# Modulated norm, projections, SSD scan, two attention branches, output projection

A Trainium2 kernel in Tile, and a series of changes to it. Each change is traced through the code, then its result is given.

The kernel normalises and modulates `x`, splits the result into `h_hi` and `h_lo`, and forms every projection on TensorE from three products of split operands, accumulated in PSUM banks. A convolution and a chunked scan run in two groups from `bpool`, while the `fill` iterator advances other projections once per chunk; a loop over eight head pairs in `apool` then computes scores, maxima and values. Branch results, gates, value blocks, row sums and reciprocals pass through DRAM tiles, and `branch_rows` reads the branch results, gates and reciprocals back for the output projection. Semaphores are generated from the recorded accesses of each tile: a read waits for the write before it, a write waits for the reads before it, and a slot is given out again only after every access of its old tile.

## The inputs

The reference program's inputs, by name, type and shape:

~~~text
x: float32 [1, 1024, 1024]
c: float32 [1, 1024]
ada_w: float32 [1, 1024, 3072]
ada_b: float32 [1, 3072]
pre_norm_w: float32 [1, 1024]
post_norm_w: float32 [1, 1024]
w_in: float32 [1, 1024, 5904]
conv_w: float32 [1, 4, 1536]
conv_b: float32 [1, 1536]
dt_bias: float32 [1, 16]
a_log: float32 [1, 16]
d_skip: float32 [1, 16]
ssm_norm_w: float32 [1, 1024]
sinks: float32 [1, 8]
w_out: float32 [1, 2048, 1024]
~~~

## The kernel

This version passes the check below.

~~~python
import math
from contextlib import ExitStack
import numpy as np
import concourse.bass as bass
import concourse.tile as tile
from concourse import bacc, bass_isa, mybir
from concourse.bass_utils import run_bass_kernel_spmd
from concourse.masks import make_identity
from concourse._compat import with_exitstack
F32 = mybir.dt.float32
F32R = mybir.dt.float32r
AF = mybir.ActivationFunctionType
ALU = mybir.AluOpType
PSUM = bass.MemoryType.PSUM
DRAM = bass.MemoryType.DRAM
P = 128
SEQ = 1024
DM = 1024
NT = SEQ // P
KT = DM // P
IN_COLS = 5904
QA, KA, VA, ZA = 0, 512, 1024, 1536
ZB, XS, BB, CB, DT = 2048, 3072, 4096, 4352, 4608
QC, ZC, KC, VC = 4624, 5136, 5648, 5776
NEG = -1.0e30
EPS = 1e-6
BLK = 192
NEAR_W, CLS_W = 256, 384
def shape_constants():
    p = np.arange(P)[:, None]
    d = np.arange(NEAR_W)[None, :] - p
    near = np.where((d >= 0) & (d <= 128), 0.0, NEG)
    mult = ((d >= 0) & (d <= 128)).astype(np.int64) + ((d >= 0) & (d <= 512) & (d % 4 == 0))
    cls = np.where(mult > 0, 8.0 * np.log(np.maximum(mult, 1)), NEG)
    tri = np.where(d[:, :P] >= 0, 1.0, 0.0)
    return np.concatenate([near, cls[:, :P], cls, tri], axis=1).astype(np.float32)
def fap(ap, off, dims):
    return bass.AP(tensor=ap.tensor, offset=ap.offset + off, ap=[list(ap.ap[0])] + [list(d) for d in dims])
def f32(ap):
    return ap.bitcast(F32)
@with_exitstack
def trunk_kernel(ctx: ExitStack, tc, x, c, ada_w, ada_b, pre_w, post_w, w_in, conv_w, conv_b,
                 dt_bias, a_log, d_skip, ssm_w, sinks, w_out, consts, out):
    nc = tc.nc
    pe, act, dve, pool = nc.tensor, nc.scalar, nc.vector, nc.gpsimd
    const = ctx.enter_context(tc.tile_pool(name="const", bufs=1))
    dram = ctx.enter_context(tc.tile_pool(name="dram", bufs=1, space=DRAM))
    pp = ctx.enter_context(tc.tile_pool(name="pp", bufs=4, space=PSUM))
    pa = ctx.enter_context(tc.tile_pool(name="pa", bufs=2, space=PSUM))
    def bank(tag="s"):
        if tag == "pp":
            t = pp.tile([P, 512], F32, tag="pp", name="pp")
        else:
            t = pa.tile([P, 512], F32, tag=tag, name="pa_" + tag)
        return t
    ident = const.tile([P, P], F32, name="ident")
    make_identity(nc, ident)
    ones = const.tile([P, P], F32, name="ones")
    dve.memset(ones, 1.0)
    zeros = const.tile([P, P], F32, name="zeros")
    dve.memset(zeros, 0.0)
    mhalf = const.tile([P, 1], F32, name="mhalf")
    dve.memset(mhalf, -0.5)
    tri = const.tile([P, P], F32, name="tri")
    y_dram = [dram.tile([P, SEQ], F32, name=f"y_dram{i}") for i in range(16)]
    z_dram = [dram.tile([P, SEQ], F32, name=f"z_dram{i}") for i in range(8)]
    v_dram = dram.tile([SEQ, 6 * BLK], F32, name="v_dram")
    l_dram = [dram.tile([2, SEQ], F32, name=f"l_dram{i}") for i in range(8)]
    m_dram = [dram.tile([2, SEQ], F32, name=f"m_dram{i}") for i in range(4)]
    r_dram = [dram.tile([2, SEQ], F32, name=f"r_dram{i}") for i in range(8)]
    ss_dram = [dram.tile([1, SEQ], F32, name=f"ss_dram{i}") for i in range(2)]
    rs_dram = [dram.tile([1, SEQ], F32, name=f"rs_dram{i}") for i in range(2)]
    at_dram = dram.tile([P, P], F32, name="at_dram")
    hpool_cm = tc.tile_pool(name="hpool", bufs=1)
    hpool = hpool_cm.__enter__()
    h_hi = [hpool.tile([P, SEQ], F32R, name=f"h_hi{i}") for i in range(KT)]
    h_lo = [hpool.tile([P, SEQ], F32R, name=f"h_lo{i}") for i in range(KT)]
    wpool_cm = tc.tile_pool(name="wpool", bufs=2)
    wpool = wpool_cm.__enter__()
    w_in_v = w_in[0].rearrange("(kt p) n -> p kt n", p=P)
    def load_w(col0, n):
        raw = wpool.tile([P, KT, P], F32, tag="w_raw", name="w_raw")
        hi = wpool.tile([P, KT, P], F32R, tag="w_hi", name="w_hi", bufs=3)
        lo = wpool.tile([P, KT, P], F32R, tag="w_lo", name="w_lo", bufs=3)
        nc.sync.dma_start(raw[:, :, :n], w_in_v[:, :, col0:col0 + n])
        act.copy(hi[:, :, :n], raw[:, :, :n])
        dve.tensor_tensor(lo[:, :, :n], raw[:, :, :n], f32(hi[:, :, :n]), op=ALU.subtract)
        return hi, lo
    def proj_step(ps, hi, lo, kt, halves=(0, 1)):
        for i, (w, h) in enumerate(((hi, h_hi), (hi, h_lo), (lo, h_hi))):
            for b in halves:
                pe.matmul(ps[b], w[:, kt, :], h[kt][:, b * 512:(b + 1) * 512],
                          start=(kt == 0 and i == 0), stop=(kt == KT - 1 and i == 2))
    def proj_t(col0):
        hi, lo = load_w(col0, P)
        ps = [bank("pp"), bank("pp")]
        for kt in range(KT):
            proj_step(ps, hi, lo, kt)
        return ps
    def proj_n(pieces, n, evac):
        tiles = []
        for k0 in range(0, KT, 3):
            nk = min(3, KT - k0)
            raw = wpool.tile([P, 3, 328], F32, tag="w_raw", name="wn_raw")
            o = 0
            for c0, m in pieces:
                nc.sync.dma_start(raw[:, :nk, o:o + m], w_in_v[:, k0:k0 + nk, c0:c0 + m])
                o += m
            hi = wpool.tile([P, 3, 328], F32R, tag="w_hi", name="wn_hi", bufs=3)
            act.copy(hi[:, :nk], raw[:, :nk])
            lo = wpool.tile([P, 3, 328], F32R, tag="w_lo", name="wn_lo", bufs=3)
            dve.tensor_tensor(lo[:, :nk], raw[:, :nk], f32(hi[:, :nk]), op=ALU.subtract)
            tiles.append((hi, lo))
        for tt in range(NT):
            ps = bank("pp")
            ts_ = slice(tt * P, (tt + 1) * P)
            for kt in range(KT):
                hi, lo = tiles[kt // 3]
                for i, (h, w) in enumerate(((h_hi, hi), (h_hi, lo), (h_lo, hi))):
                    pe.matmul(ps[:, :n], h[kt][:, ts_], w[:, kt % 3, :n],
                              start=(kt == 0 and i == 0), stop=(kt == KT - 1 and i == 2))
            evac(tt, ps)
            yield
    def row_bcast(ap, n):
        return bass.AP(tensor=ap.tensor, offset=ap.offset, ap=[[0, P], [1, n]])
    rows1 = const.tile([40, P], F32, name="rows1")
    nc.sync.dma_start(rows1[0:8, :], c.rearrange("o (t p) -> (o t) p", p=P))
    nc.gpsimd.dma_start(rows1[8:16, :], pre_w.rearrange("o (t p) -> (o t) p", p=P))
    nc.scalar.dma_start(rows1[16:40, :], ada_b.rearrange("o (t p) -> (o t) p", p=P))
    st_cm = tc.tile_pool(name="startup", bufs=1)
    st = st_cm.__enter__()
    x_v = x[0].rearrange("(tt p) d -> p tt d", p=P)
    x_sb = st.tile([P, NT, DM], F32, name="x_sb")
    ada_v = ada_w[0].rearrange("(kt p) n -> p kt n", p=P)
    def load_ada(j):
        t = st.tile([P, KT, 2, P], F32, tag="ada", name="ada_t", bufs=5)
        for part in range(2):
            nc.sync.dma_start(t[:, :, part, :], ada_v[:, :, part * DM + j * P:part * DM + (j + 1) * P])
        return t
    def load_x(tts):
        for tt in tts:
            nc.sync.dma_start(x_sb[:, tt, :], x_v[:, tt, :])
    first_cols = (BB, CB, XS)
    ada_t = [load_ada(0)]
    load_x(range(4))
    first_w = [load_w(first_cols[0], P)]
    ada_t.append(load_ada(1))
    first_w.append(load_w(first_cols[1], P))
    load_x(range(4, 8))
    for j in range(2, KT):
        ada_t.append(load_ada(j))
        if j == 3:
            first_w.append(load_w(first_cols[2], P))
    nc.sync.dma_start(tri, consts[:, NEAR_W + CLS_W:])
    rows2 = const.tile([68, P], F32, name="rows2")
    nc.sync.dma_start(rows2[0:48, :], conv_w[0].rearrange("k (t p) -> (k t) p", p=P))
    nc.sync.dma_start(rows2[48:60, :], conv_b.rearrange("o (t p) -> (o t) p", p=P))
    nc.sync.dma_start(rows2[60:68, :], ssm_w.rearrange("o (t p) -> (o t) p", p=P))
    dsk = const.tile([8, 2], F32, name="dsk")
    nc.sync.dma_start(dsk, d_skip.rearrange("o (t h) -> (o t) h", h=2))
    dtb = const.tile([P, 16], F32, name="dtb")
    nc.sync.dma_start(dtb, row_bcast(dt_bias, 16))
    aneg = const.tile([P, 16], F32, name="aneg")
    nc.sync.dma_start(aneg, row_bcast(a_log, 16))
    sink_b = const.tile([P, 8], F32, name="sink_b")
    nc.sync.dma_start(sink_b, row_bcast(sinks, 8))
    act.activation(mhalf[:, 0:1], mhalf[:, 0:1], AF.Copy)
    with tc.high_priority():
        ps_c = bank()
        pe.transpose(ps_c[:, :40], rows1, ident[:40, :40])
        cols1 = const.tile([P, 40], F32, name="cols1")
        dve.tensor_copy(cols1, ps_c[:, :40])
        c_th = st.tile([P, 8], F32, name="c_th")
        act.activation(c_th, cols1[:, 0:8], AF.Tanh, scale=0.5)
        dve.tensor_scalar(c_th, c_th, 1.0, 0.5, op0=ALU.add, op1=ALU.mult)
        c_act = const.tile([P, 8], F32, name="c_act")
        dve.tensor_tensor(c_act, c_th, cols1[:, 0:8], op=ALU.mult)
    pre_c = cols1[:, 8:16]
    shift_b = cols1[:, 16:24]
    scale_b1 = const.tile([P, 8], F32, name="scale_b1")
    dve.tensor_scalar(scale_b1, cols1[:, 24:32], 1.0, None, op0=ALU.add)
    ssq = st.tile([P, NT], F32, name="ssq")
    rstd = st.tile([P, NT], F32, name="rstd")
    def normalise(tt):
        sq_junk = st.tile([P, DM], F32, tag="sq_junk", name="sq_junk")
        act.activation(sq_junk, x_sb[:, tt, :], AF.Square, accum_out=ssq[:, tt:tt + 1])
        pool.tensor_scalar(rstd[:, tt:tt + 1], ssq[:, tt:tt + 1], 1.0 / DM, EPS, op0=ALU.mult, op1=ALU.add)
        pool.tensor_tensor(rstd[:, tt:tt + 1], rstd[:, tt:tt + 1], mhalf, op=ALU.pow)
        dve.tensor_scalar(x_sb[:, tt, :], x_sb[:, tt, :], rstd[:, tt:tt + 1], None, op0=ALU.mult)
    def modulation(j, n_pe=0):
        a_t = ada_t[j]
        acc = st.tile([P, 2 * P], F32, tag="ada_acc", name="ada_acc", bufs=2)
        dve.tensor_scalar(acc, a_t[:, 0], c_act[:, 0:1], None, op0=ALU.mult)
        for k in range(1, KT - n_pe):
            dve.scalar_tensor_tensor(acc, a_t[:, k], c_act[:, k:k + 1], acc, op0=ALU.mult, op1=ALU.add)
        ps_m = bank()
        for part in range(2):
            for k in range(KT - n_pe, KT):
                pe.matmul(ps_m[:, part:part + 1], a_t[:, k, part, :], c_act[:, k:k + 1],
                          start=(k == KT - n_pe), stop=False)
            pe.matmul(ps_m[:, part:part + 1], acc[:, part * P:(part + 1) * P], ones[:, 0:1],
                      start=(n_pe == 0), stop=True)
        sc = st.tile([P, 2], F32, tag="sc", name="sc", bufs=3)
        dve.tensor_scalar(sc[:, 0:1], ps_m[:, 0:1], shift_b[:, j:j + 1], None, op0=ALU.add)
        dve.tensor_scalar(sc[:, 1:2], ps_m[:, 1:2], scale_b1[:, j:j + 1], pre_c[:, j:j + 1],
                          op0=ALU.add, op1=ALU.mult)
        return sc
    def channels(j, b, sc):
        ps_t = bank()
        for i in range(4):
            pe.transpose(ps_t[:, i * P:(i + 1) * P], x_sb[:, b * 4 + i, j * P:(j + 1) * P], ident)
        hs = slice(b * 512, (b + 1) * 512)
        h_f = st.tile([P, 512], F32, tag="h_f", name="h_f", bufs=4)
        act.activation(h_hi[j][:, hs], ps_t, AF.Identity, bias=sc[:, 0:1], scale=sc[:, 1:2])
        act.activation(h_f, ps_t, AF.Identity, bias=sc[:, 0:1], scale=sc[:, 1:2])
        dve.tensor_tensor(h_lo[j][:, hs], h_f, f32(h_hi[j][:, hs]), op=ALU.subtract)
    first_ps = [[bank("pp"), bank("pp")], [bank("pp"), bank("pp")], [bank("o"), bank("o")]]
    def first_steps(j, halves, tiles):
        for n in tiles:
            proj_step(first_ps[n], *first_w[n], j, halves)
    scs = [modulation(0, 4)]
    for tt in range(4):
        normalise(tt)
    channels(0, 0, scs[0])
    scs.append(modulation(1, 4))
    first_steps(0, (0,), (0, 1))
    channels(1, 0, scs[1])
    for tt in range(4, 8):
        normalise(tt)
    channels(0, 1, scs[0])
    first_steps(1, (0,), (0, 1))
    channels(1, 1, scs[1])
    first_steps(0, (1,), (0, 1))
    for j in range(2, KT + 1):
        if j < KT:
            scs.append(modulation(j, 3 if j < 3 else 0))
            for b in range(2):
                channels(j, b, scs[j])
        if j == 2:
            first_steps(1, (1,), (0, 1))
        else:
            if j == 4:
                for k in range(3):
                    first_steps(k, (0, 1), (2,))
            first_steps(j - 1, (0, 1), (0, 1) if j < 4 else (0, 1, 2))
    st_cm.__exit__(None, None, None)
    bp_cm = tc.tile_pool(name="bpool", bufs=2)
    bp = bp_cm.__enter__()
    rows3 = bp.tile([8, P], F32, name="rows3", tag="rows3", bufs=1)
    dve.tensor_scalar(rows3.rearrange("t (h p) -> t h p", h=2), fap(dsk, 0, [[1, 2], [0, 64]]), 0.5, None,
                      op0=ALU.mult)
    ps_c = bank()
    pe.transpose(ps_c[:, 0:68], rows2, ident[:68, :68])
    pe.transpose(ps_c[:, 128:136], rows3, ident[:8, :8])
    cols2 = const.tile([P, 68], F32, name="cols2")
    act.copy(cols2, ps_c[:, 0:68])
    d_c = const.tile([P, 8], F32, name="d_c")
    act.copy(d_c, ps_c[:, 128:136])
    ssm_c = const.tile([P, 8], F32, name="ssm_c")
    dve.tensor_scalar(ssm_c, cols2[:, 60:68], 0.5, None, op0=ALU.mult)
    act.activation(aneg, aneg, AF.Exp)
    dve.tensor_scalar(aneg, aneg, -1.0, None, op0=ALU.mult)
    eps_c = const.tile([P, 1], F32, name="eps_c")
    dve.memset(eps_c, EPS)
    def conv_tile(ps, ct, dst):
        raw = bp.tile([P, SEQ + 4], F32, tag="conv_raw", name="conv_raw")
        acc = dst
        pool.memset(raw[:, 0:3], 0.0)
        for b in range(2):
            hs = slice(b * 512, (b + 1) * 512)
            act.copy(raw[:, 3 + b * 512:3 + (b + 1) * 512], ps[b])
            act.activation(acc[:, hs], ps[b], AF.Identity, bias=cols2[:, 48 + ct:49 + ct],
                           scale=cols2[:, 36 + ct:37 + ct])
        for k in (2, 1, 0):
            dve.scalar_tensor_tensor(acc, raw[:, k:k + SEQ], cols2[:, 12 * k + ct:12 * k + ct + 1], acc,
                                     op0=ALU.mult, op1=ALU.add)
        th = raw[:, 3:3 + SEQ]
        act.activation(th, acc, AF.Tanh, scale=0.5)
        dve.scalar_tensor_tensor(dst, th, 1.0, acc, op0=ALU.add, op1=ALU.mult)
    def gate_tile(pool_, tag, bufs, col0):
        ps = proj_t(col0)
        g = pool_.tile([P, SEQ], F32, tag=tag, name=tag, bufs=bufs)
        for b in range(2):
            hs = slice(b * 512, (b + 1) * 512)
            act.activation(g[:, hs], ps[b], AF.Tanh, scale=0.5)
            dve.scalar_tensor_tensor(g[:, hs], g[:, hs], 1.0, ps[b], op0=ALU.add, op1=ALU.mult)
        return g
    def conv_group(g, first=None):
        bt = bp.tile([P, SEQ], F32, tag="bc", name="bt", bufs=3)
        conv_tile(first[0] if first else proj_t(BB + g * P), 8 + g, bt)
        ct = bp.tile([P, SEQ], F32, tag="bc", name="ct", bufs=3)
        conv_tile(first[1] if first else proj_t(CB + g * P), 10 + g, ct)
        xs = []
        for i in range(4):
            xt = bp.tile([P, SEQ], F32, tag="xs", name="xs", bufs=5)
            conv_tile(first[2] if first and i == 0 else proj_t(XS + (4 * g + i) * P), 4 * g + i, xt)
            xs.append(xt)
        return bt, ct, xs
    grp0 = conv_group(0, first_ps)
    dt = const.tile([P, NT, 16], F32, name="dt")
    v_st1 = bp.tile([P, 632], F32, tag="v_st1", name="v_st1", bufs=1)
    pool.memset(v_st1, 1.0)
    def evac_n1(tt, ps):
        dve.tensor_copy(dt[:, tt, :], ps[:, 0:16])
        act.copy(fap(v_st1, 0, [[BLK, 2], [1, 64]]), fap(ps, 16, [[64, 2], [1, 64]]))
        act.copy(fap(v_st1, P, [[BLK, 2], [1, 64]]), fap(ps, 16, [[64, 2], [1, 64]]))
        act.copy(fap(v_st1, 2 * BLK, [[P, 2], [1, 64]]), fap(ps, 144, [[64, 2], [1, 64]]))
        act.copy(v_st1[:, 3 * BLK:3 * BLK + 56], ps[:, 272:328])
        nc.scalar.dma_start(v_dram[tt * P:(tt + 1) * P, 0:632], v_st1)
    for _ in proj_n([(DT, 16), (VC, P), (VA, 184)], 328, evac_n1):
        pass
    def small(name):
        t = bp.tile([P, NT, 16], F32, name=name, tag="sm_" + name, bufs=1)
        return t
    dve.tensor_tensor(dt, dt, fap(dtb, 0, [[0, NT], [1, 16]]), op=ALU.add)
    sp_u = small("sp_u")
    dve.scalar_tensor_tensor(sp_u, dt, -1.0, dt, op0=ALU.mult, op1=ALU.max)
    act.activation(sp_u, sp_u, AF.Exp, scale=-1.0)
    sp_z = small("sp_z")
    dve.tensor_scalar(sp_z, sp_u, 2.0, None, op0=ALU.add)
    dve.reciprocal(sp_z, sp_z)
    dve.tensor_tensor(sp_z, sp_z, sp_u, op=ALU.mult)
    sp_q = small("sp_q")
    dve.tensor_tensor(sp_q, sp_z, sp_z, op=ALU.mult)
    dve.tensor_scalar(sp_u, sp_q, 2.0 / 15.0, 2.0 / 13.0, op0=ALU.mult, op1=ALU.add)
    for n in (11, 9, 7, 5, 3, 1):
        dve.tensor_tensor(sp_u, sp_u, sp_q, op=ALU.mult)
        dve.tensor_scalar(sp_u, sp_u, 2.0 / n, None, op0=ALU.add)
    dve.tensor_tensor(sp_u, sp_u, sp_z, op=ALU.mult)
    dve.scalar_tensor_tensor(dt, dt, 0.0, sp_u, op0=ALU.max, op1=ALU.add)
    dta = small("dta")
    dve.tensor_tensor(dta, dt, fap(aneg, 0, [[0, NT], [1, 16]]), op=ALU.mult)
    dta_f = dta.rearrange("p t h -> p (t h)")
    acum = const.tile([P, NT, 16], F32, name="acum")
    acum_f = acum.rearrange("p t h -> p (t h)")
    ps_a = bank()
    pe.matmul(ps_a[:, 0:P], tri, dta_f, start=True, stop=True)
    act.copy(acum_f, ps_a[:, 0:P])
    ps_a2 = bank("o")
    pe.matmul(ps_a2[:, 0:P], ones, dta_f, start=True, stop=True)
    cd = const.tile([P, NT, 16], F32, name="cd")
    act.activation(cd.rearrange("p t h -> p (t h)"), ps_a2[:, 0:P], AF.Exp)
    dte = const.tile([P, NT, 16], F32, name="dte")
    dte_f = dte.rearrange("p t h -> p (t h)")
    dve.tensor_tensor(dte_f, ps_a2[:, 0:P], acum_f, op=ALU.subtract)
    act.activation(dte_f, dte_f, AF.Exp)
    dve.tensor_scalar(dt, dt, 0.125, None, op0=ALU.mult)
    dve.tensor_tensor(dte, dte, dt, op=ALU.mult)
    ps_a3 = bank()
    pe.transpose(ps_a3[:, 0:P], acum_f, ident)
    acum_t = bp.tile([P, P], F32, tag="acum_t", name="acum_t", bufs=1)
    act.copy(acum_t, ps_a3[:, 0:P])
    nc.sync.dma_start(at_dram, acum_t)
    def ssd_group(g, bt, ct, xs, fill):
        h0 = 8 * g
        bn = bp.tile([P, NT, P], F32, tag="bn", name="bn", bufs=1)
        for b in range(2):
            ps = bank()
            for i in range(4):
                pe.transpose(ps[:, i * P:(i + 1) * P], bt[:, (4 * b + i) * P:(4 * b + i + 1) * P], ident)
            act.copy(bn[:, 4 * b:4 * b + 4, :].rearrange("p t n -> p (t n)"), ps)
        h = bp.tile([P, 512], F32, tag="h", name="h", bufs=1)
        for ch in range(NT):
            cs = slice(ch * P, (ch + 1) * P)
            ab = bp.tile([P, 8, P], F32, tag="ab", name="ab", bufs=3)
            nc.sync.dma_start(ab.rearrange("p h l -> p (h l)"),
                              bass.AP(tensor=at_dram.tensor, offset=at_dram[ch * 16 + h0:ch * 16 + h0 + 1, :].offset,
                                      ap=[[0, P], [1, 8 * P]]))
            if ch:
                e = bp.tile([P, 4, P], F32, tag="e", name="e")
                for r in range(2):
                    act.activation(e[64 * r:64 * r + 64], fap(ab[64 * r:64 * r + 64], r * P, [[2 * P, 4], [1, P]]), AF.Exp)
            for i in range(8):
                dve.tensor_scalar(ab[:, i, :], ab[:, i, :], acum[:, ch, h0 + i:h0 + i + 1], 0.0,
                                  op0=ALU.subtract, op1=ALU.min)
            act.activation(ab, ab, AF.Exp)
            ps_g = bank()
            pe.matmul(ps_g[:, 0:P], bt[:, cs], ct[:, cs], start=True, stop=True)
            gm = bp.tile([P, P], F32, tag="gm", name="gm")
            dve.tensor_tensor(gm, ps_g[:, 0:P], tri, op=ALU.mult)
            dve.tensor_tensor(ab, ab, fap(gm, 0, [[0, 8], [1, P]]), op=ALU.mult)
            ps_x = bank("o")
            for i in range(4):
                pe.transpose(ps_x[:, i * P:(i + 1) * P], xs[i][:, cs], ident)
            ps_x8 = ps_x.rearrange("p (h d) -> p h d", h=8)
            xdt = bp.tile([P, 8, 64], F32, tag="xdt", name="xdt")
            dve.tensor_tensor(xdt, ps_x8, fap(dt, ch * 16 + h0, [[1, 8], [0, 64]]), op=ALU.mult)
            if ch < NT - 1:
                xde = bp.tile([P, 8, 64], F32, tag="xde", name="xde")
                dve.tensor_tensor(xde, ps_x8, fap(dte, ch * 16 + h0, [[1, 8], [0, 64]]), op=ALU.mult)
            ps_d = bank()
            for i in range(4):
                for r in range(2):
                    pe.matmul(ps_d[64 * r:64 * r + 64, i * P:(i + 1) * P], xdt[:, 2 * i + r, :], ab[:, 2 * i + r, :],
                              start=True, stop=True)
            if ch:
                ps_o = bank("o")
                for i in range(4):
                    pe.matmul(ps_o[:, i * P:(i + 1) * P], h[:, i * P:(i + 1) * P], ct[:, cs], start=True, stop=True)
                e_f = e.rearrange("p h l -> p (h l)")
                dve.tensor_tensor(e_f, ps_o, e_f, op=ALU.mult)
                dve.tensor_tensor(e_f, ps_d, e_f, op=ALU.add)
            for i in range(4):
                dve.scalar_tensor_tensor(xs[i][:, cs], xs[i][:, cs], d_c[:, 4 * g + i:4 * g + i + 1],
                                         e[:, i, :] if ch else ps_d[:, i * P:(i + 1) * P], op0=ALU.mult, op1=ALU.add)
            if ch < NT - 1:
                ps_s = bank()
                pe.matmul(ps_s, bn[:, ch, :], xde.rearrange("p h d -> p (h d)"), start=True, stop=True)
                if ch == 0:
                    dve.tensor_copy(h, ps_s)
                else:
                    h8 = h.rearrange("p (h d) -> p h d", h=8)
                    dve.tensor_tensor(h8, h8, fap(cd, ch * 16 + h0, [[1, 8], [0, 64]]), op=ALU.mult)
                    dve.tensor_tensor(h, h, ps_s, op=ALU.add)
            next(fill, None)
    def finish_group(g, xs):
        ssum = bp.tile([P, SEQ], F32, tag="ssum", name="ssum", bufs=1)
        for i in range(4):
            z2 = gate_tile(bp, "z2", 2, ZB + (4 * g + i) * P)
            dve.tensor_tensor(xs[i], xs[i], z2, op=ALU.mult)
            if i == 0:
                act.activation(ssum, xs[i], AF.Square)
            else:
                act.activation(z2, xs[i], AF.Square)
                pool.tensor_tensor(ssum, ssum, z2, op=ALU.add)
            nc.gpsimd.dma_start(y_dram[4 + 4 * g + i], xs[i])
        for b in range(2):
            hs = slice(b * 512, (b + 1) * 512)
            ps = bank()
            pe.matmul(ps[0:1, :], ones[:, 0:1], ssum[:, hs], start=True, stop=True)
            sr = bp.tile([1, 512], F32, tag="e", name="sr")
            act.copy(sr, ps[0:1, :])
            nc.scalar.dma_start(ss_dram[g][:, hs], sr)
        st8 = const.tile([P, 8], F32, name=f"st8_{g}")
        nc.sync.dma_start(st8, ss_dram[g].rearrange("o (p j) -> (o p) j", j=8))
        dve.tensor_scalar(st8, st8, 1.0 / (4 * 512), EPS, op0=ALU.mult, op1=ALU.add)
        pool.tensor_tensor(st8, st8, fap(mhalf, 0, [[0, 8]]), op=ALU.pow)
        nc.sync.dma_start(rs_dram[g].rearrange("o (p j) -> (o p) j", j=8), st8)
    v_st2 = bp.tile([P, 520], F32, tag="v_st2", name="v_st2", bufs=1)
    pool.memset(v_st2, 1.0)
    def evac_n2(tt, ps):
        act.copy(v_st2[:, 0:8], ps[:, 0:8])
        act.copy(v_st2[:, 72:136], ps[:, 8:72])
        for i in range(2):
            act.copy(fap(v_st2, 136 + BLK * i, [[P, 2], [1, 64]]), fap(ps, 72 + P * i, [[64, 2], [1, 64]]))
        nc.scalar.dma_start(v_dram[tt * P:(tt + 1) * P, 632:1152], v_st2)
    def z_tile(pool_, pr):
        g = gate_tile(pool_, "z2", 2, (ZA + pr * P) if pr < 4 else (ZC + (pr - 4) * P))
        nc.gpsimd.dma_start(z_dram[pr], g)
    def z_tiles(prs):
        for pr in prs:
            if pr is not None:
                z_tile(bp, pr)
            yield
    ssd_group(0, *grp0, proj_n([(VA + 184, 328)], 328, evac_n2))
    finish_group(0, grp0[2])
    grp1 = conv_group(1)
    ssd_group(1, *grp1, z_tiles([0, None, 1, None, 2, None, 3, None]))
    finish_group(1, grp1[2])
    bp_cm.__exit__(None, None, None)
    ap_cm = tc.tile_pool(name="apool", bufs=2)
    ap = ap_cm.__enter__()
    masks = ap.tile([P, NEAR_W + CLS_W], F32, tag="masks", name="masks", bufs=1)
    nc.sync.dma_start(masks, consts[:, 0:NEAR_W + CLS_W])
    sink8 = const.tile([P, 8], F32, name="sink8")
    dve.tensor_scalar(sink8, sink_b, 8.0, None, op0=ALU.mult)
    k_lo = []
    for d in (0, 64):
        kl = ap.tile([P, SEQ], F32R, tag=f"k_lo{d}", name=f"k_lo{d}", bufs=1)
        for i in range(8):
            dve.tensor_copy(kl[64 - d:128 - d, i * P:(i + 1) * P], zeros[64 - d:128 - d, :])
        k_lo.append(kl)
    def v_near(blk):
        v = ap.tile([P, NT, BLK], F32, tag="v", name="v_near", bufs=3)
        nc.sync.dma_start(v, v_dram.rearrange("(tt p) n -> p tt n", p=P)[:, :, blk * BLK:(blk + 1) * BLK])
        return v
    def v_class(blk):
        v = ap.tile([P, NT, BLK], F32, tag="v", name="v_class", bufs=3)
        src = v_dram.rearrange("(kb p r) n -> p kb r n", p=P, r=4)
        for kb in range(2):
            nc.sync.dma_start(v[:, 4 * kb:4 * kb + 4, :], src[:, kb, :, blk * BLK:(blk + 1) * BLK])
        return v
    def q_stack(ps, r, d):
        q = ap.tile([P, SEQ], F32R, tag="q_st", name="q_st", bufs=3)
        for b in range(2):
            hs = slice(b * 512, (b + 1) * 512)
            act.copy(q[d:d + 64, hs], ps[b][r:r + 64, :])
            dve.tensor_tensor(q[64 - d:128 - d, hs], ps[b][r:r + 64, :], f32(q[d:d + 64, hs]), op=ALU.subtract)
        return q
    def k_stacks(ps, d):
        kh = ap.tile([P, SEQ], F32R, tag="k_hi", name="k_hi")
        kl = k_lo[d // 64]
        for b in range(2):
            hs = slice(b * 512, (b + 1) * 512)
            act.copy(kh[d:d + 64, hs], ps[b][d:d + 64, :])
            act.copy(kh[64 - d:128 - d, hs], ps[b][d:d + 64, :])
            dve.tensor_tensor(kl[d:d + 64, hs], ps[b][d:d + 64, :], f32(kh[d:d + 64, hs]), op=ALU.subtract)
        return kh, kl
    def attn_scores(q, ks, near_only, sink=None):
        t = ap.tile([P, 27 * P], F32, tag="t", name="t")
        co = 15 * P
        def scores(dst, k_ap, q_ap):
            for i, k in enumerate(ks):
                pe.matmul(dst, k_ap(k), q_ap, start=(i == 0), stop=(i == 1))
        for kp in range(4):
            ps = bank()
            for i in range(2):
                kb = 2 * kp + i
                n = P if kb == 7 else 256
                scores(ps[:, 256 * i:256 * i + n], lambda k: k[:, kb * P:(kb + 1) * P], q[:, kb * P:kb * P + n])
            if kp < 3:
                dve.tensor_tensor(t[:, 512 * kp:512 * kp + 512], ps, fap(masks, 0, [[0, 2], [1, 256]]), op=ALU.add)
            else:
                dve.tensor_tensor(t[:, 1536:1792], ps[:, 0:256], masks[:, 0:256], op=ALU.add)
                dve.tensor_tensor(t[:, 1792:1920], ps[:, 256:384], masks[:, 0:P], op=ALU.add)
        if not near_only:
            for c_ in range(4):
                ps = bank()
                q_ap = fap(q, c_, [[4, 256]])
                for kb in range(2):
                    scores(ps[:, 256 - 256 * kb:512 - 256 * kb], lambda k: fap(k, 512 * kb + c_, [[4, P]]), q_ap)
                dve.tensor_tensor(t[:, co + CLS_W * c_:co + CLS_W * (c_ + 1)], ps[:, P:512],
                                  masks[:, NEAR_W:NEAR_W + CLS_W], op=ALU.add)
        mbs = []
        for b in range(2):
            mx = ap.tile([P, 512], F32, tag="mx", name="mx")
            mb = ap.tile([P, 512], F32, tag="mb", name="mb", bufs=3)
            prev, diag = (fap(t, P + 768 * b + P * i, [[256, 3 + b], [1, P]]) for i in range(2))
            mxn = mx if b else mx[:, P:512]
            if near_only:
                dve.scalar_tensor_tensor(mxn, prev, sink8[:, sink:sink + 1], diag, op0=ALU.max, op1=ALU.max)
                if b == 0:
                    dve.tensor_scalar(mx[:, 0:P], t[:, 0:P], sink8[:, sink:sink + 1], None, op0=ALU.max)
            else:
                dve.tensor_tensor(mxn, prev, diag, op=ALU.max)
                if b == 0:
                    dve.tensor_tensor(mx[:, P:512], mx[:, P:512], fap(t, co + P + 32, [[1, 96], [CLS_W, 4]]), op=ALU.max)
                    dve.tensor_tensor(mx[:, 0:P], t[:, 0:P], fap(t, co + P, [[1, 32], [CLS_W, 4]]), op=ALU.max)
                else:
                    dve.tensor_tensor(mx, mx, fap(t, co, [[1, P], [CLS_W, 4]]), op=ALU.max)
                    dve.tensor_tensor(mx, mx, fap(t, co + 256, [[1, P], [CLS_W, 4]]), op=ALU.max)
            pool.partition_all_reduce(mb, mx, P, bass_isa.ReduceOp.max)
            mbs.append(mb)
        return t, mbs
    def attn_values(t, mbs, r, vn, vc, o_dst, l_dst, m_dst=None):
        co = 15 * P
        for b, mb in enumerate(mbs):
            hs = slice(512 * b, 512 * b + 512)
            n_near = 3 + b
            if b == 0:
                dve.tensor_tensor(t[:, 0:P], t[:, 0:P], mb[:, 0:P], op=ALU.subtract)
            tv = fap(t, P + 768 * b, [[256, n_near], [P, 2], [1, P]])
            dve.tensor_tensor(tv, tv, fap(mb, 0 if b else P, [[P, n_near], [0, 2], [1, P]]), op=ALU.subtract)
            nv = t[:, 7 * P * b:(7 + 8 * b) * P]
            act.activation(nv, nv, AF.Exp, scale=0.125)
            if vc is not None:
                if b == 0:
                    tv = fap(t, co + P, [[CLS_W, 4], [1, P]])
                    mv = fap(mb, 0, [[1, 4], [4, P]])
                else:
                    tv = fap(t, co, [[CLS_W, 4], [256, 2], [1, P]])
                    mv = fap(mb, 0, [[1, 4], [0, 2], [4, P]])
                dve.tensor_tensor(tv, tv, mv, op=ALU.subtract)
                act.activation(tv, tv, AF.Exp, scale=0.125)
        for b, mb in enumerate(mbs):
            hs = slice(512 * b, 512 * b + 512)
            o_ps = bank("o")
            vs = slice(64 * r, 64 * r + 128)
            mm = []
            if b == 0:
                near = [(0, 0, 2), (1, 2, 2), (2, 4, 2), (3, 6, 1)]
            else:
                near = [(3, 7, 1), (4, 8, 2), (5, 10, 2), (6, 12, 2), (7, 14, 1)]
            for kb, blk, n in near:
                col = max(kb - 4 * b, 0)
                mm.append((o_ps[:, col * P:(col + n) * P], vn[:, kb, vs], t[:, blk * P:(blk + n) * P]))
            if vc is not None:
                for c_ in range(4):
                    for kb in range(1 + b):
                        off = co + CLS_W * c_ + (P + P * b if kb == 0 else 0)
                        mm.append((fap(o_ps, c_, [[4, P]]), vc[:, 4 * kb + c_, vs], t[:, off:off + P]))
            for i, (dst, st_, mv) in enumerate(mm):
                pe.matmul(dst, st_, mv, start=(i == 0), stop=(i == len(mm) - 1), skip_group_check=True)
            osb = ap.tile([P, 512], F32, tag="osb", name="osb")
            act.copy(osb, o_ps)
            nc.scalar.dma_start(o_dst[64 * r:64 * r + 64, hs], osb[64 * r:64 * r + 64])
            nc.scalar.dma_start(l_dst[r:r + 1, hs], osb[64 - 64 * r:65 - 64 * r])
            if m_dst is not None:
                nc.sync.dma_start(m_dst[r:r + 1, hs], mb[0:1])
    def rows8(d):
        return d.rearrange("h (p j) -> p h j", j=8)
    def denominators(pr, sink=None):
        lr = ap.tile([P, 2, 8], F32, tag="lr", name="lr")
        nc.sync.dma_start(lr, rows8(l_dram[pr]))
        if sink is not None:
            mr = ap.tile([P, 2, 8], F32, tag="mr", name="mr")
            nc.sync.dma_start(mr, rows8(m_dram[pr - 4]))
            dve.scalar_tensor_tensor(mr, mr, -0.125, fap(sink_b, sink, [[1, 2], [0, 8]]), op0=ALU.mult, op1=ALU.add)
            act.activation(mr, mr, AF.Exp)
            dve.tensor_tensor(lr, lr, mr, op=ALU.add)
        dve.tensor_scalar(lr, lr, 2.0, None, op0=ALU.mult)
        dve.reciprocal(lr, lr)
        nc.sync.dma_start(rows8(r_dram[pr]), lr)
    ps_k = proj_t(KC)
    k_c = [k_stacks(ps_k, 0), k_stacks(ps_k, 64)]
    pending = []
    gpw = const.tile([P, DM], F32, name="gpw")
    def out_gate(k):
        g_t = wpool.tile([P, DM], F32, tag="w_raw", name="g_t")
        if k < KT:
            nc.sync.dma_start(g_t, ada_v[:, k, 2 * DM:3 * DM])
            if k == 0:
                dve.tensor_scalar(gpw, g_t, c_act[:, 0:1], None, op0=ALU.mult)
            else:
                dve.scalar_tensor_tensor(gpw, g_t, c_act[:, k:k + 1], gpw, op0=ALU.mult, op1=ALU.add)
        elif k == KT:
            nc.sync.dma_start(g_t, bass.AP(tensor=ada_b.tensor, offset=ada_b[0:1, 2 * DM:].offset, ap=[[0, P], [1, DM]]))
            for b in range(2):
                hs = slice(b * 512, (b + 1) * 512)
                ps = bank()
                pe.matmul(ps, ones, gpw[:, hs], start=True, stop=True)
                dve.tensor_tensor(gpw[:, hs], ps, g_t[:, hs], op=ALU.add)
        else:
            nc.sync.dma_start(g_t, row_bcast(post_w, DM))
            dve.tensor_tensor(gpw, gpw, g_t, op=ALU.mult)
    late = []
    def finish_head():
        args, den = pending.pop(0)
        attn_values(*args)
        if late:
            denominators(*late.pop(0))
        if den:
            late.append(den)
    for pr in range(8):
        if pr < 4:
            kv = pr // 2
            if pr % 2 == 0:
                vn, vc = v_near(kv), None
            ps_q = proj_t(QC + pr * P)
        else:
            vn, vc = v_near(pr - 2), v_class(pr - 2)
            ps_k = proj_t(KA + (pr - 4) * P)
            k_a = [k_stacks(ps_k, 0), k_stacks(ps_k, 64)]
            ps_q = proj_t(QA + (pr - 4) * P)
        for r in range(2):
            if pr < 4:
                q = q_stack(ps_q, 64 * r, 64 * kv)
                t, mbs = attn_scores(q, k_c[kv], True, 2 * pr + r)
                args = (t, mbs, r, vn, None, y_dram[12 + pr], l_dram[4 + pr], m_dram[pr])
                den = (4 + pr, 2 * pr)
            else:
                q = q_stack(ps_q, 64 * r, 64 * r)
                t, mbs = attn_scores(q, k_a[r], False)
                args = (t, mbs, r, vn, vc, y_dram[pr - 4], l_dram[pr - 4])
                den = (pr - 4,)
            if pending:
                finish_head()
            pending.append((args, den if r else None))
            if r == 0 and pr % 2 == 1:
                z_tile(ap, 4 + pr // 2)
            if 2 <= 2 * pr + r < 12:
                out_gate(2 * pr + r - 2)
    finish_head()
    denominators(*late.pop(0))
    order = list(range(4, 12)) + list(range(12, 16)) + list(range(4))
    wo = {}
    def load_wo(pool_, kt, hi, lo):
        raw = pool_.tile([P, DM], F32, tag="w_raw", name="wo_raw")
        nc.sync.dma_start(raw, w_out[0][kt * P:(kt + 1) * P, :])
        act.copy(hi, raw)
        dve.tensor_tensor(lo, raw, f32(hi), op=ALU.subtract)
        wo[kt] = (hi, lo)
    def branch_rows(pool_, kt, c0, n):
        yr = pool_.tile([P, n], F32, tag="y_raw", name="y_raw", bufs=2 if pool_ is wpool else 4)
        nc.sync.dma_start(yr, y_dram[kt][:, c0:c0 + n])
        rr = pool_.tile([P, n], F32, tag="r_raw", name="r_raw", bufs=2 if pool_ is wpool else 3)
        if 4 <= kt < 12:
            src = rs_dram[(kt - 4) // 4][0:1, c0:c0 + n]
            nc.sync.dma_start(rr, bass.AP(tensor=src.tensor, offset=src.offset, ap=[[0, P], [1, n]]))
            dve.scalar_tensor_tensor(yr, yr, ssm_c[:, kt - 4:kt - 3], rr, op0=ALU.mult, op1=ALU.mult)
        else:
            pr = kt if kt < 4 else kt - 8
            zr = pool_.tile([P, n], F32, tag="z_raw", name="z_raw", bufs=3)
            nc.sync.dma_start(zr, z_dram[pr][:, c0:c0 + n])
            for h_ in range(2):
                src = r_dram[pr][h_:h_ + 1, c0:c0 + n]
                nc.sync.dma_start(rr[64 * h_:64 * h_ + 64], bass.AP(tensor=src.tensor, offset=src.offset, ap=[[0, 64], [1, n]]))
            dve.tensor_tensor(yr, yr, zr, op=ALU.mult)
            dve.tensor_tensor(yr, yr, rr, op=ALU.mult)
        yh = pool_.tile([P, n], F32R, tag="w_hi", name="y_hi", bufs=3)
        act.copy(yh, yr)
        yl = pool_.tile([P, n], F32R, tag="w_lo", name="y_lo", bufs=3)
        dve.tensor_tensor(yl, yr, f32(yh), op=ALU.subtract)
        return yh, yl
    def out_step(pool_, pss, t0, n):
        kt = order[n]
        yh, yl = branch_rows(pool_, kt, t0 * P, 256)
        hi, lo = wo[kt]
        for i in range(2):
            for b in range(2):
                hs = slice(b * 512, (b + 1) * 512)
                for m, (s_, w_) in enumerate(((yh, hi), (yh, lo), (yl, hi))):
                    pe.matmul(pss[i][b], s_[:, i * P:(i + 1) * P], w_[:, hs],
                              start=(n == 0 and m == 0), stop=(n == 15 and m == 2))
    for i in range(8):
        load_wo(wpool, order[i], h_hi[i], h_lo[i])
    ps01 = [[bank("pp"), bank("pp")] for _ in range(2)]
    for n in range(8):
        out_step(wpool, ps01, 0, n)
    ps23 = [[bank("s"), bank("o")] for _ in range(2)]
    for n in range(8):
        out_step(wpool, ps23, 2, n)
    ap_cm.__exit__(None, None, None)
    op_cm = tc.tile_pool(name="opool", bufs=2)
    op = op_cm.__enter__()
    for i in range(8, 16):
        hi = op.tile([P, DM], F32R, name=f"wo_hi{i}", bufs=1)
        lo = op.tile([P, DM], F32R, name=f"wo_lo{i}", bufs=1)
        load_wo(wpool, order[i], hi, lo)
    for n in range(8, 16):
        out_step(op, ps01, 0, n)
    def finish_rows(tt, ps):
        ysb = op.tile([P, DM], F32, tag="ysb", name="ysb")
        xr = op.tile([P, DM], F32, tag="xr", name="xr")
        nc.sync.dma_start(xr, x_v[:, tt, :])
        sq = op.tile([P, 2], F32, tag="sq", name="sq")
        for b in range(2):
            hs = slice(b * 512, (b + 1) * 512)
            act.activation(ysb[:, hs], ps[b], AF.Square, accum_out=sq[:, b:b + 1])
            dve.tensor_tensor(ysb[:, hs], ps[b], gpw[:, hs], op=ALU.mult)
        rs = op.tile([P, 1], F32, tag="rs", name="rs")
        pool.tensor_tensor(rs, sq[:, 0:1], sq[:, 1:2], op=ALU.add)
        pool.tensor_scalar(rs, rs, 1.0 / DM, EPS, op0=ALU.mult, op1=ALU.add)
        pool.tensor_tensor(rs, rs, mhalf, op=ALU.pow)
        dve.scalar_tensor_tensor(xr, ysb, rs, xr, op0=ALU.mult, op1=ALU.add)
        nc.scalar.dma_start(out[0][tt * P:(tt + 1) * P, :], xr)
    for n in range(8, 16):
        out_step(op, ps23, 2, n)
    for i in range(2):
        finish_rows(i, ps01[i])
    for i in range(2):
        finish_rows(2 + i, ps23[i])
    for t0 in (4, 6):
        pss = [[bank("pp"), bank("pp")] if t0 == 4 else [bank("s"), bank("o")] for _ in range(2)]
        for n in range(16):
            out_step(op, pss, t0, n)
        for i in range(2):
            finish_rows(t0 + i, pss[i])
    op_cm.__exit__(None, None, None)
    wpool_cm.__exit__(None, None, None)
    hpool_cm.__exit__(None, None, None)
def kernel(x, c, ada_w, ada_b, pre_norm_w, post_norm_w, w_in, conv_w, conv_b, dt_bias, a_log, d_skip,
           ssm_norm_w, sinks, w_out):
    arrays = {"x": x, "c": c, "ada_w": ada_w, "ada_b": ada_b, "pre_norm_w": pre_norm_w, "post_norm_w": post_norm_w,
              "w_in": w_in, "conv_w": conv_w, "conv_b": conv_b, "dt_bias": dt_bias, "a_log": a_log,
              "d_skip": d_skip, "ssm_norm_w": ssm_norm_w, "sinks": sinks, "w_out": w_out,
              "consts": shape_constants()}
    arrays = {n: np.ascontiguousarray(a) for n, a in arrays.items()}
    nc = bacc.Bacc("TRN2", target_bir_lowering=False, num_devices=1)
    aps = [nc.dram_tensor(n, a.shape, mybir.dt.from_np(a.dtype), kind="ExternalInput").ap() for n, a in arrays.items()]
    out = nc.dram_tensor("out", arrays["x"].shape, F32, kind="ExternalOutput").ap()
    with tile.TileContext(nc) as tc:
        trunk_kernel(tc, *aps, out)
    r = run_bass_kernel_spmd(nc, [arrays], core_ids=[0])
    return r.results[0]["out"]
~~~

## The check

Each version is built for the chip and then run in the instruction-level simulator with its race detector on. The run must end, and the outputs must be finite and agree with the reference within bounds. A version can fail by a data race (a PSUM bank conflict among them), a semaphore race, a deadlock, NaN or inf, wrong values, a read of memory that it has not written, or a refusal by the build. The simulator fills memory that was never written with NaN and refuses most reads of bytes that still belong to an earlier tile. Tile gives a tile its slot at its first write; tiles of one tag take their slots in the order in which the code first writes them, while other ready work may be reordered; a deadlock over slots is found when the kernel is built.

## Change 1, to the kernel above

~~~diff
--- before.py
+++ after.py
@@ -306,9 +306,8 @@
         act.copy(fap(v_st1, P, [[BLK, 2], [1, 64]]), fap(ps, 16, [[64, 2], [1, 64]]))
         act.copy(fap(v_st1, 2 * BLK, [[P, 2], [1, 64]]), fap(ps, 144, [[64, 2], [1, 64]]))
         act.copy(v_st1[:, 3 * BLK:3 * BLK + 56], ps[:, 272:328])
-        nc.scalar.dma_start(v_dram[tt * P:(tt + 1) * P, 0:632], v_st1)
-    for _ in proj_n([(DT, 16), (VC, P), (VA, 184)], 328, evac_n1):
-        pass
+        nc.sync.dma_start(v_dram[tt * P:(tt + 1) * P, 0:632], v_st1)
+    proj_n([(DT, 16), (VC, P), (VA, 184)], 328, evac_n1)
     def small(name):
         t = bp.tile([P, NT, 16], F32, name=name, tag="sm_" + name, bufs=1)
         return t
~~~

The change moves the `v_st1` store in `evac_n1` to the sync queue and replaces the `for` loop over the first `proj_n` with a bare call. Two things are to be checked: whether each store of `v_st1` is ordered before the next row tile's copies overwrite it, and whether the call as written runs the body of `proj_n` so that `dt` and `v_dram` columns 0:632 are written.

`v_st1` is one tile of 632 columns, filled once by `pool.memset(v_st1, 1.0)`. In `evac_n1` four `act.copy` calls per row tile overwrite its value columns and the store reads them. Both are recorded accesses of the same tile, so the copies for row tile `tt + 1` wait for the store of row tile `tt` to complete, whichever queue issues it. The move to sync breaks nothing.

`proj_n` holds a `yield` after `evac(tt, ps)`, so it is a generator function. The bare call builds a generator object and runs none of its body: no weight load, no matmul, none of the eight `evac(tt, ps)` calls. `dve.tensor_copy(dt[:, tt, :], ps[:, 0:16])` in `evac_n1` is the write that should fill `dt`. The next access, `dve.tensor_tensor(dt, dt, fap(dtb, 0, [[0, NT], [1, 16]]), op=ALU.add)`, waits for `dtb` and reads 128 columns of `dt` that nothing wrote.

Columns 0:632 of `v_dram` stay unwritten too, but `v_near` and `v_class` read them only after both `ssd_group` calls and `bp_cm.__exit__`. The read of `dt` is met first.

Verdict: it reads memory that it has not written, or goes out of bounds.

Result: the version read memory that it had not written, or went out of bounds.

~~~text
RuntimeError: Attempt to read data for sbuf tensor dt_959 (id: 123) accessed memory that's uninitialized
~~~

## Change 2, to the kernel above

~~~diff
--- before.py
+++ after.py
@@ -26,6 +26,7 @@
 EPS = 1e-6
 BLK = 192
 NEAR_W, CLS_W = 256, 384
+N_RELU = 8
 def shape_constants():
     p = np.arange(P)[:, None]
     d = np.arange(NEAR_W)[None, :] - p
@@ -371,9 +372,14 @@
                 for r in range(2):
                     act.activation(e[64 * r:64 * r + 64], fap(ab[64 * r:64 * r + 64], r * P, [[2 * P, 4], [1, P]]), AF.Exp)
             for i in range(8):
-                dve.tensor_scalar(ab[:, i, :], ab[:, i, :], acum[:, ch, h0 + i:h0 + i + 1], 0.0,
-                                  op0=ALU.subtract, op1=ALU.min)
-            act.activation(ab, ab, AF.Exp)
+                a_col = acum[:, ch, h0 + i:h0 + i + 1]
+                if i < N_RELU:
+                    act.activation(ab[:, i, :], ab[:, i, :], AF.Relu, bias=a_col, scale=-1.0)
+                else:
+                    dve.tensor_scalar(ab[:, i, :], ab[:, i, :], a_col, 0.0, op0=ALU.subtract, op1=ALU.min)
+            act.activation(ab[:, 0:N_RELU], ab[:, 0:N_RELU], AF.Exp, scale=-1.0)
+            if N_RELU < 8:
+                act.activation(ab[:, N_RELU:8], ab[:, N_RELU:8], AF.Exp)
             ps_g = bank()
             pe.matmul(ps_g[:, 0:P], bt[:, cs], ct[:, cs], start=True, stop=True)
             gm = bp.tile([P, P], F32, tag="gm", name="gm")
@@ -452,10 +458,18 @@
             if pr is not None:
                 z_tile(bp, pr)
             yield
-    ssd_group(0, *grp0, proj_n([(VA + 184, 328)], 328, evac_n2))
+    def paced(it, counts):
+        for n in counts:
+            for _ in range(n):
+                next(it, None)
+            yield
+    def fill_0():
+        yield from paced(proj_n([(VA + 184, 328)], 328, evac_n2), [2, 2, 2, 3])
+        yield from z_tiles([0, 1, None, 2])
+    ssd_group(0, *grp0, fill_0())
     finish_group(0, grp0[2])
     grp1 = conv_group(1)
-    ssd_group(1, *grp1, z_tiles([0, None, 1, None, 2, None, 3, None]))
+    ssd_group(1, *grp1, z_tiles([3, None, 4, 5, None, 6, None, 7]))
     finish_group(1, grp1[2])
     bp_cm.__exit__(None, None, None)
     ap_cm = tc.tile_pool(name="apool", bufs=2)
@@ -471,11 +485,11 @@
             dve.tensor_copy(kl[64 - d:128 - d, i * P:(i + 1) * P], zeros[64 - d:128 - d, :])
         k_lo.append(kl)
     def v_near(blk):
-        v = ap.tile([P, NT, BLK], F32, tag="v", name="v_near", bufs=3)
+        v = ap.tile([P, NT, BLK], F32, tag="v", name="v_near", bufs=4)
         nc.sync.dma_start(v, v_dram.rearrange("(tt p) n -> p tt n", p=P)[:, :, blk * BLK:(blk + 1) * BLK])
         return v
     def v_class(blk):
-        v = ap.tile([P, NT, BLK], F32, tag="v", name="v_class", bufs=3)
+        v = ap.tile([P, NT, BLK], F32, tag="v", name="v_class", bufs=4)
         src = v_dram.rearrange("(kb p r) n -> p kb r n", p=P, r=4)
         for kb in range(2):
             nc.sync.dma_start(v[:, 4 * kb:4 * kb + 4, :], src[:, kb, :, blk * BLK:(blk + 1) * BLK])
@@ -601,9 +615,6 @@
         dve.tensor_scalar(lr, lr, 2.0, None, op0=ALU.mult)
         dve.reciprocal(lr, lr)
         nc.sync.dma_start(rows8(r_dram[pr]), lr)
-    ps_k = proj_t(KC)
-    k_c = [k_stacks(ps_k, 0), k_stacks(ps_k, 64)]
-    pending = []
     gpw = const.tile([P, DM], F32, name="gpw")
     def out_gate(k):
         g_t = wpool.tile([P, DM], F32, tag="w_raw", name="g_t")
@@ -624,43 +635,49 @@
             nc.sync.dma_start(g_t, row_bcast(post_w, DM))
             dve.tensor_tensor(gpw, gpw, g_t, op=ALU.mult)
     late = []
-    def finish_head():
-        args, den = pending.pop(0)
-        attn_values(*args)
+    def prep_q(pr):
+        ps = proj_t(QC + pr * P if pr < 4 else QA + (pr - 4) * P)
+        return [q_stack(ps, 64 * r, 64 * (pr // 2 if pr < 4 else r)) for r in range(2)]
+    def values(pr, r, t, mbs):
         if late:
             denominators(*late.pop(0))
-        if den:
-            late.append(den)
+        if pr < 4:
+            attn_values(t, mbs, r, vn, None, y_dram[12 + pr], l_dram[4 + pr], m_dram[pr])
+        else:
+            attn_values(t, mbs, r, vn, vc, y_dram[pr - 4], l_dram[pr - 4])
+        if r:
+            late.append((4 + pr, 2 * pr) if pr < 4 else (pr - 4,))
+    ps_k = proj_t(KC)
+    ks = [k_stacks(ps_k, 0), k_stacks(ps_k, 64)]
+    qs = prep_q(0)
+    vn, vc = v_near(0), None
+    last = None
     for pr in range(8):
-        if pr < 4:
-            kv = pr // 2
-            if pr % 2 == 0:
-                vn, vc = v_near(kv), None
-            ps_q = proj_t(QC + pr * P)
-        else:
-            vn, vc = v_near(pr - 2), v_class(pr - 2)
-            ps_k = proj_t(KA + (pr - 4) * P)
-            k_a = [k_stacks(ps_k, 0), k_stacks(ps_k, 64)]
-            ps_q = proj_t(QA + (pr - 4) * P)
         for r in range(2):
             if pr < 4:
-                q = q_stack(ps_q, 64 * r, 64 * kv)
-                t, mbs = attn_scores(q, k_c[kv], True, 2 * pr + r)
-                args = (t, mbs, r, vn, None, y_dram[12 + pr], l_dram[4 + pr], m_dram[pr])
-                den = (4 + pr, 2 * pr)
+                t, mbs = attn_scores(qs[r], ks[pr // 2], True, 2 * pr + r)
             else:
-                q = q_stack(ps_q, 64 * r, 64 * r)
-                t, mbs = attn_scores(q, k_a[r], False)
-                args = (t, mbs, r, vn, vc, y_dram[pr - 4], l_dram[pr - 4])
-                den = (pr - 4,)
-            if pending:
-                finish_head()
-            pending.append((args, den if r else None))
-            if r == 0 and pr % 2 == 1:
-                z_tile(ap, 4 + pr // 2)
+                t, mbs = attn_scores(qs[r], ks[r], False)
+            if r == 0:
+                if last:
+                    values(*last)
+                if pr >= 4:
+                    vn, vc = v_near(pr - 2), v_class(pr - 2)
+                elif pr == 2:
+                    vn = v_near(1)
+                if 3 <= pr < 7:
+                    ps_k = proj_t(KA + (pr - 3) * P)
+                    k0 = k_stacks(ps_k, 0)
+            else:
+                if 3 <= pr < 7:
+                    ks = [k0, k_stacks(ps_k, 64)]
+                if pr < 7:
+                    qs = prep_q(pr + 1)
+                values(*last)
+            last = (pr, r, t, mbs)
             if 2 <= 2 * pr + r < 12:
                 out_gate(2 * pr + r - 2)
-    finish_head()
+    values(*last)
     denominators(*late.pop(0))
     order = list(range(4, 12)) + list(range(12, 16)) + list(range(4))
     wo = {}
~~~

The change moves the SSD clamp to ScalarE, spreads projections and gates over both `fill` iterators, gives tag `v` four slots, and reorders the attention loop. Two things are to be checked: whether `values` reads the `vn` and `vc` that belong to the head in `last`, and whether `k_stacks` rewrites `k_lo` and the `k_hi` slots only after the scores that read their old contents.

From `pr` 4 on, `v_near(pr - 2), v_class(pr - 2)` run at `r == 0`, below the `values(*last)` of head `(pr - 1, 1)`. Head `(pr, 0)` is handled at `r == 1`, and head `(pr, 1)` at the next `r == 0`, above the next reload, or after the loop for `pr` 7, so both read the pair loaded for `pr`. `v_near(0)` serves `pr` 0 and 1, `v_near(1)` serves 2 and 3. The fifth and sixth `v` tiles, at `pr` 5, take slots last read for heads (1, 1) and (3, 1), both handled earlier; at `pr` 6 and 7 the slots were last read for heads (4, 1) and (5, 1), handled earlier too.

`ks` holds two `k_hi` slots and the two `k_lo` tiles. The first `ks[0]` is last read by the scores of (1, 1); `k0 = k_stacks(ps_k, 0)` first runs at (3, 0), while `ks[1]` stays intact for the scores of (3, 1). `k_stacks(ps_k, 64)` stands below those scores. For `pr` 4 to 6 the `d = 0` rewrite follows the scores of `(pr, 0)` and the `d = 64` rewrite those of `(pr, 1)`. Each read precedes its overwrite in the code, so the tracked write waits for it.

Verdict: it passes the check.

Result: the version passed the check.

## Change 3, to the kernel above

~~~diff
--- before.py
+++ after.py
@@ -423,7 +423,7 @@
             else:
                 act.activation(z2, xs[i], AF.Square)
                 pool.tensor_tensor(ssum, ssum, z2, op=ALU.add)
-            nc.gpsimd.dma_start(y_dram[4 + 4 * g + i], xs[i])
+            nc.sync.dma_start(y_dram[4 + 4 * g + i], xs[i])
         for b in range(2):
             hs = slice(b * 512, (b + 1) * 512)
             ps = bank()
~~~

The change issues the `y_dram` stores of `xs[i]` in `finish_group` from the sync queue instead of the gpsimd queue. Two things are to be checked: whether each store of `xs[i]` finishes before `conv_group(1)` reuses its slot and before `branch_rows` reads `y_dram`, and whether the sync queue, waiting there for the gated `xs[i]`, holds back no load on which that product depends.

Tag `xs` has five slots and group 0 holds four. `conv_group(1)` writes its first `xt` into the fifth; the other three need slots of group 0, each released only after every access of the old tile, the store included. The first write, `act.activation(acc[:, hs], ps[b], AF.Identity`, therefore waits for the store's completion. `branch_rows` reads `y_dram[kt]` on sync too, and the Trainium skill, page "DMA: Bandwidth & Descriptors", says a shared queue does not order a read after a write. The order comes from the tracked read of the DRAM tile, which waits for the store's semaphore.

The product `dve.tensor_tensor(xs[i], xs[i], z2, op=ALU.mult)` needs the `raw` load of `load_w` for `z2` and the `ab` loads of `ssd_group`. All are its predecessors, so they are issued on sync before the store that reads the product. Behind a waiting store stand loads for `i + 1`, which product `i` does not use. Those loads wait for a `w_raw` slot, freed by `act.copy` and a subtract, neither of which waits on them. No circle forms.

Verdict: it passes the check.

Result: the version passed the check.

## Change 4, to the kernel above

~~~diff
--- before.py
+++ after.py
@@ -583,8 +583,8 @@
                 pe.matmul(dst, st_, mv, start=(i == 0), stop=(i == len(mm) - 1), skip_group_check=True)
             osb = ap.tile([P, 512], F32, tag="osb", name="osb")
             act.copy(osb, o_ps)
-            nc.scalar.dma_start(o_dst[64 * r:64 * r + 64, hs], osb[64 * r:64 * r + 64])
-            nc.scalar.dma_start(l_dst[r:r + 1, hs], osb[64 - 64 * r:65 - 64 * r])
+            nc.sync.dma_start(o_dst[64 * r:64 * r + 64, hs], osb[64 * r:64 * r + 64])
+            nc.sync.dma_start(l_dst[r:r + 1, hs], osb[64 - 64 * r:65 - 64 * r])
             if m_dst is not None:
                 nc.sync.dma_start(m_dst[r:r + 1, hs], mb[0:1])
     def rows8(d):
~~~

The change issues the two `osb` stores in `attn_values`, to `o_dst` and `l_dst`, from the sync queue instead of the scalar queue. Two things are to be checked: whether both stores finish reading `osb` before its slot is rewritten and land before `denominators` and `branch_rows` read them, and whether a store waiting on the sync queue blocks no load that its own `osb` needs.

`osb` has the two slots of `apool`, and each `attn_values` fills one per half. The third `osb` needs the first slot, which is released only after both of its stores complete, so `act.copy(osb, o_ps)` waits for them. `l_dram[pr]` gets four stores, two heads by two halves; `denominators` for the pair is called by a later `finish_head`, or after the loop for the last pair, and its load of `lr` is a tracked read of that DRAM tile. `branch_rows` reads `y_dram` after the loop in the same tracked way. Each read waits for the stores' semaphores, not for queue position.

The Trainium skill, page "DMA: Bandwidth & Descriptors", puts a DMA's wait on the issuing sequencer, so a waiting store holds what stands behind it. Its `osb` needs weights, `masks`, `vn` and `vc`, all predecessors already issued. The first tight load is `v_class(3)`, whose pattern `v_class(4)` and `v_class(5)` repeat: it needs the slot of `v_near(2)`, read for head (4, 1). Those matmuls need `o` banks copied out for head (4, 0), and these copies need `osb` slots freed by stores of head (3, 1), written earlier. Head (4, 1) is handled in the code after that load, but its matmuls need nothing issued behind the load, so they are scheduled first as ready work; the other waits of this chain point backward.

Verdict: it passes the check.

Result: the version passed the check.
